# A change to a kernel

A Trainium2 kernel in Tile. Each change is traced through the code before it is run; then its result is given, and at the end why.

## The inputs

From the reference program:

~~~python
D_MODEL = 1024
BATCH = 1
SEQ = 512
DEPTH = 2
D_FF = 2816
MLSTM_HEADS = 4
MLSTM_HEAD_DIM = 64
MLSTM_WIDTH = MLSTM_HEADS * MLSTM_HEAD_DIM
MLSTM_CHUNK = 64
SSM_HEADS = 8
SSM_HEAD_DIM = 64
SSM_WIDTH = SSM_HEADS * SSM_HEAD_DIM
SSM_STATE = 128
SSM_GROUPS = 2
SSM_CONV = 4
SSM_CONV_DIM = SSM_WIDTH + 2 * SSM_GROUPS * SSM_STATE
SSM_CHUNK = 128
DIFF_HEADS = 4
DIFF_QK_DIM = 32
DIFF_V_DIM = 64
DIFF_WIDTH = DIFF_HEADS * DIFF_V_DIM
Q_BLOCK = 128
REL_BUCKETS = 32
REL_MAX_DIST = 128
D_MIX = MLSTM_WIDTH + SSM_WIDTH + DIFF_WIDTH
IN_SPLIT_SIZES = (MLSTM_WIDTH, MLSTM_WIDTH, MLSTM_WIDTH, MLSTM_WIDTH, MLSTM_HEADS, MLSTM_HEADS,
                  SSM_WIDTH, SSM_CONV_DIM, SSM_HEADS,
                  2 * DIFF_HEADS * DIFF_QK_DIM, 2 * DIFF_HEADS * DIFF_QK_DIM, DIFF_WIDTH)
D_IN = sum(IN_SPLIT_SIZES)
NORM_EPS = 1e-6
kernel_name = 'hymba_style_mlstm_ssd_diffattn_macaron'
~~~

The reference program's inputs, by name, type and shape:

~~~text
x: float32 [1, 512, 1024]
ffn1_norm_w: float32 [2, 1024]
ffn1_w_gate: float32 [2, 1024, 2816]
ffn1_w_up: float32 [2, 1024, 2816]
ffn1_w_down: float32 [2, 2816, 1024]
mix_norm_w: float32 [2, 1024]
w_in: float32 [2, 1024, 3344]
mlstm_gate_bias: float32 [2, 2, 4]
mlstm_norm_w: float32 [2, 256]
ssm_conv_w: float32 [2, 4, 1024]
ssm_conv_b: float32 [2, 1024]
ssm_dt_bias: float32 [2, 8]
ssm_A_log: float32 [2, 8]
ssm_D: float32 [2, 8]
ssm_norm_w: float32 [2, 512]
diff_q_norm_w: float32 [2, 2, 32]
diff_k_norm_w: float32 [2, 2, 32]
diff_lambda: float32 [2, 4, 32]
diff_subln_w: float32 [2, 64]
rel_bias: float32 [32, 4]
w_out: float32 [2, 1024, 1024]
ffn2_norm_w: float32 [2, 1024]
ffn2_w_gate: float32 [2, 1024, 2816]
ffn2_w_up: float32 [2, 1024, 2816]
ffn2_w_down: float32 [2, 2816, 1024]
~~~

## The kernel

This version passes the check below.

~~~python
import math
from contextlib import ExitStack, nullcontext
import numpy as np
import concourse.bass as bass
import concourse.tile as tile
from concourse import mybir
from concourse._compat import with_exitstack
F32 = mybir.dt.float32
F32R = mybir.dt.float32r
I32 = mybir.dt.int32
AF = mybir.ActivationFunctionType
ALU = mybir.AluOpType
AX = mybir.AxisListType
PSUM = bass.MemoryType.PSUM
DRAM = bass.MemoryType.DRAM
P = 128
S = 512
NB = S // P
DM = 1024
KD = DM // P
DFF = 2816
KF = DFF // P
DEPTH = 2
EPS = 1e-6
NEG = -1.0e30
NREL = 640
NBIG = 3
CB, RX, HB = 2, 6, 5
WHEN = ((3, 4, 6, 7, 9, 10, 12, 13), (3, 5, 7, 9, 11, 13, 15, 17))
PV_N1, PV_NM, PV_N2, PV_YW, PV_CW, PV_CB, PV_Q, PV_K, PV_N = 0, 8, 16, 24, 32, 64, 72, 73, 74
BC_GB, BC_AL, BC_D, BC_LAM, BC_N = 0, 16, 24, 32, 160
WIN_Q = KD * 272
WIN_Z, WIN_V, WIN_O = WIN_Q + 4096, WIN_Q + 8192, WIN_Q + 10240
CN_ID, CN_TRI, CN_SUF, CN_MSK, CN_N = 0, 128, 256, 384, 512
@with_exitstack
def hybrid_kernel(ctx, tc, aps, phases):
    nc = tc.nc
    pe, act, dve, pool = nc.tensor, nc.scalar, nc.vector, nc.gpsimd
    const = ctx.enter_context(tc.tile_pool(name="const", bufs=1))
    res = ctx.enter_context(tc.tile_pool(name="res", bufs=1))
    hand = ctx.enter_context(tc.tile_pool(name="hand", bufs=1))
    wp = ctx.enter_context(tc.tile_pool(name="wp", bufs=1))
    tp = ctx.enter_context(tc.tile_pool(name="tp", bufs=1))
    acc_pool = ctx.enter_context(tc.tile_pool(name="accp", bufs=3, space=PSUM))
    aux_pool = ctx.enter_context(tc.tile_pool(name="auxp", bufs=3, space=PSUM))
    sum_pool = ctx.enter_context(tc.tile_pool(name="sump", bufs=1, space=PSUM))
    side_pool = ctx.enter_context(tc.tile_pool(name="sidep", bufs=1, space=PSUM))
    dram = ctx.enter_context(tc.tile_pool(name="dram", bufs=1, space=DRAM))
    def acc():
        return acc_pool.tile([P, S], F32, name="acc", tag="acc")
    def aux():
        return aux_pool.tile([P, S], F32, name="aux", tag="aux")
    def side():
        return side_pool.tile([P, S], F32, name="side", tag="side")
    def total():
        return sum_pool.tile([P, S], F32, name="po", tag="po")
    x = [res.tile([P, S], F32, name=f"x{d}") for d in range(KD)]
    sqacc = res.tile([P, S], F32, name="sqacc")
    rsb = res.tile([P, S], F32, name="rsb")
    def handed(n, shape, dtype, name):
        return hand.tile(shape, dtype, name=name, tag=f"a{n}")
    parts = {}
    pv = const.tile([P, DEPTH * PV_N], F32, name="pv")
    cn = const.tile([P, CN_N], F32, name="cn")
    bc = const.tile([P, DEPTH * BC_N], F32, name="bc")
    ident = cn[:, CN_ID:CN_ID + P]
    tri = cn[:, CN_TRI:CN_TRI + P]
    suf = cn[:, CN_SUF:CN_SUF + P]
    ones = const.tile([P, P], F32, name="ones")
    dve.memset(ones, 1.0)
    WPC = 1024
    def load(src, soon=True):
        n = src.shape[1]
        with tc.high_priority() if soon else nullcontext():
            raw = wp.tile([P, WPC], F32, name="raw", tag="raw", bufs=4)
            nc.sync.dma_start(out=raw[:, :n], in_=src)
        return raw
    def split(raw, lo, n, eng=dve):
        with tc.high_priority():
            hi = wp.tile([P, WPC], F32R, name="whi", tag="whi", bufs=3)
            lw = wp.tile([P, WPC], F32R, name="wlo", tag="wlo", bufs=3)
            act.copy(hi[:, :n], raw[:, lo:lo + n])
            eng.tensor_tensor(lw[:, :n], raw[:, lo:lo + n], hi[:, :n].bitcast(F32), ALU.subtract)
        return hi, lw
    def mm3(out, lh, ll, rh, rl, first, last, skip=False):
        pe.matmul(out, lh, rh, start=first, stop=False, skip_group_check=skip)
        pe.matmul(out, lh, rl, start=False, stop=False, skip_group_check=skip)
        pe.matmul(out, ll, rh, start=False, stop=last, skip_group_check=skip)
    def square(d, tmp):
        if d == 0:
            act.activation(sqacc, x[d], AF.Square)
        else:
            sq = tmp()
            act.activation(sq, x[d], AF.Square)
            dve.tensor_tensor(sqacc, sqacc, sq, ALU.add)
    def prep(d, wcol, tmp):
        w = pv[:, wcol + d:wcol + d + 1]
        if d == 0:
            parts["xh"], parts["xl"] = [], []
        if d % 4 == 0:
            h4 = handed(d // 4, [P, 4, S], F32R, "xh4")
            l4 = handed(2 + d // 4, [P, 4, S], F32R, "xl4")
            parts["xh"] += [h4[:, n] for n in range(4)]
            parts["xl"] += [l4[:, n] for n in range(4)]
        xh, xl = parts["xh"][d], parts["xl"][d]
        act.activation(xh, x[d], AF.Copy, scale=w)
        dve.scalar_tensor_tensor(xl, x[d], w, xh.bitcast(F32), ALU.mult, ALU.subtract)
        square(d, tmp)
    def rstd(ssq, n, vq=None, src=None):
        shape = list(ssq.shape)
        w = 1
        for m in shape[1:]:
            w *= m
        v, q = vq or (tp.tile(shape, F32, name="rs_v", tag="rs_v%d" % w), tp.tile(shape, F32, name="rs_q", tag="rs_q%d" % w))
        dve.tensor_scalar(v, ssq if src is None else src, 1.0 / n, EPS, ALU.mult, ALU.add)
        dve.tensor_scalar(ssq.bitcast(I32), v.bitcast(I32), -0.5, float(0x5F3759DF), ALU.mult, ALU.add)
        for _ in range(3):
            dve.tensor_tensor(q, ssq, ssq, ALU.mult)
            dve.scalar_tensor_tensor(q, q, -0.5, v, ALU.mult, ALU.mult)
            dve.scalar_tensor_tensor(ssq, q, 1.5, ssq, ALU.add, ALU.mult)
    def rms_of_x():
        ps = aux()
        for j in range(NB):
            pe.matmul(ps[:, j:j + 1], sqacc[:, j * P:(j + 1) * P], ones[:, 0:1], start=True, stop=True)
        rst = tp.tile([P, NB], F32, name="rst", tag="rst", bufs=2)
        dve.tensor_copy(rst, ps[:, 0:NB])
        rstd(rst, DM)
        return rst
    def spread(rst):
        pb = aux()
        for j in range(NB):
            pe.matmul(pb[:, j * P:(j + 1) * P], rst[:, j:j + 1].broadcast_to([P, P]), ident, start=True, stop=True)
        act.copy(rsb, pb)
    STEPS = (("11", 0, "X"), ("s1", 3, "Y"), ("s2", 4, "X"), ("s4", 2, "Y"), ("s3", 5, "X"), ("12", 1, "Z"), ("22", 6, "X"))
    def ffn(l, which, nxt, first, ctx3):
        wcol = l * PV_N + (PV_N2 if which else PV_N1)
        fp = ctx3.enter_context(tc.tile_pool(name=f"f{l}{which}", bufs=1, reuse_waits="tile"))
        def cbig(name):
            return fp.tile([P, 2, 4, 256], F32, name=name, tag="c", bufs=CB)
        def tmp():
            return fp.tile([P, S], F32, name="sq", tag="sq", bufs=2)
        def loadx(src, soon=True):
            with tc.high_priority() if soon else nullcontext():
                raw = fp.tile([P, WPC], F32, name="rx", tag="rx", bufs=RX)
                nc.sync.dma_start(out=raw, in_=src)
            return raw
        def blocks_of(p):
            w = aps["wgu"][l, which, p]
            soon = not first or p > 1
            r = {"11": loadx(w[0], soon), "s1": loadx(w[2], soon)}
            with tc.high_priority() if soon else nullcontext():
                pool.dma_start(out=r["s1"], in_=w[3], accum_op=ALU.add)
            r["21"] = loadx(w[2], soon)
            r["s4"] = loadx(w[1], soon)
            r["12"] = load(w[1], soon)
            r["22"] = load(w[3], soon)
            return r
        raws0 = {}
        if first:
            with tc.high_priority():
                nc.sync.dma_start(out=pv, in_=aps["pv"])
                for n in range(2):
                    raws0[n] = load(aps["wgu"][l, which, 0, n])
                    for d in range(n, KD, 2):
                        nc.sync.dma_start(out=x[d], in_=aps["xT"][:, d, :])
                nc.sync.dma_start(out=cn, in_=aps["cn"])
                nc.sync.dma_start(out=bc, in_=aps["bc"])
            for d in range(KD):
                prep(d, wcol, tmp)
        xh, xl = parts["xh"], parts["xl"]
        xT = [handed(4 + n, [P, 4, 2, 256], F32R, f"xT{n}") for n in range(3)]
        neg = fp.tile([P, KD], F32, name="neg")
        dve.tensor_scalar(neg, pv[:, wcol:wcol + KD], -1.0, None, ALU.mult)
        t4 = fp.tile([P, 4, 256], F32, name="t4", tag="hh", bufs=HB)
        left, right = slice(0, 256), slice(256, 512)
        hF = {}
        def x_of(f, k):
            if 3 <= f < 6:
                return xT[f - 3][:, k, 0], xT[f - 3][:, k, 1]
            d, t = ((2 * k, left), (2 * k + 1, left), (2 * k + 1, right), None, None, None, (2 * k, right))[f]
            return xh[d][:, t], xl[d][:, t]
        def sums(n):
            for i in range(4):
                a, b = x[2 * i], x[2 * i + 1]
                w0, w1 = pv[:, wcol + 2 * i:wcol + 2 * i + 1], pv[:, wcol + 2 * i + 1:wcol + 2 * i + 2]
                n0, n1 = neg[:, 2 * i:2 * i + 1], neg[:, 2 * i + 1:2 * i + 2]
                if n == 0:
                    d0 = fp.tile([P, 2, 256], F32, name="d0", tag="sn", bufs=4)[:, 0]
                    dve.tensor_tensor(d0, a[:, right], a[:, left], ALU.subtract)
                    act.activation(t4[:, i], d0, AF.Copy, scale=w0)
                    v = t4[:, i]
                elif n == 1:
                    dve.scalar_tensor_tensor(t4[:, i], b[:, right], n1, t4[:, i], ALU.mult, ALU.add)
                    v = t4[:, i]
                else:
                    v = fp.tile([P, 2, 256], F32, name="t3", tag="sn", bufs=4)[:, 0]
                    act.activation(v, b[:, right], AF.Copy, scale=w1)
                    dve.scalar_tensor_tensor(v, a[:, right], n0, v, ALU.mult, ALU.add)
                hi, lo = xT[n][:, i, 0], xT[n][:, i, 1]
                act.copy(hi, v)
                dve.tensor_tensor(lo, v, hi.bitcast(F32), ALU.subtract)
        def last_sum():
            for i in range(4):
                w1 = pv[:, wcol + 2 * i + 1:wcol + 2 * i + 2]
                dve.scalar_tensor_tensor(t4[:, i], x[2 * i + 1][:, left], w1, t4[:, i], ALU.mult, ALU.add)
                hi, lo = x_of(6, i)
                act.copy(hi, t4[:, i])
                dve.tensor_tensor(lo, t4[:, i], hi.bitcast(F32), ALU.subtract)
        def rms():
            ps = side()
            tc.keep_in_program_order(pe.matmul(ps, ones, sqacc, start=True, stop=True))
            rstd(rsb, DM, (tmp(), tmp()), ps)
        def gate_up0(after):
            w = aps["wgu"][l, which, 0]
            c = cbig("c")
            ps = {}
            for n in range(4):
                m, par = divmod(n, 2)
                raw = raws0[n] if n in raws0 else load(w[n], not first)
                hi, lw = split(raw, 0, 1024)
                for s in range(2):
                    if par == 0:
                        ps[s, m] = aux() if m else acc()
                    for k in range(4):
                        cc = slice(s * 512 + k * P, s * 512 + (k + 1) * P)
                        d = 2 * k + par
                        mm3(ps[s, m], hi[:, cc], lw[:, cc], xh[d], xl[d], d == 0, d == KD - 1)
                after(n)
                if par == 1:
                    for s in range(2):
                        dve.tensor_tensor(c[:, s, 2 * m:2 * m + 2].rearrange("p a b -> p (a b)"), ps[s, m], rsb, ALU.mult)
            silu_gate(0, c)
        def gate_up(p, after):
            raws = blocks_of(p)
            c = cbig("c")
            ps, copies = {}, {}
            for n, (name, f, where) in enumerate(STEPS):
                if name in ("s2", "s3"):
                    a, b = (raws["11"], raws["s1"]) if name == "s2" else (raws["11"], raws["21"])
                    with tc.high_priority():
                        raws[name] = fp.tile([P, WPC], F32, name=name, tag="S", bufs=2)
                        dve.tensor_tensor(raws[name], a, b, ALU.subtract)
                        if name == "s2":
                            pool.dma_start(out=raws["s4"], in_=raws["s2"], accum_op=ALU.add)
                hi, lw = split(raws[name], 0, 1024)
                if name in ("11", "s1", "s2"):
                    copies[name] = fp.tile([P, 2, 256], F32, name="sn", tag="sn", bufs=4)
                for s in range(2):
                    new = (s, where) not in ps
                    if new:
                        ps[s, where] = (total() if s and p % 2 else acc()) if where == "X" else aux()
                    out = ps[s, where][:, 0:256]
                    for k in range(4):
                        cc = slice(s * 512 + k * P, s * 512 + (k + 1) * P)
                        mm3(out, hi[:, cc], lw[:, cc], *x_of(f, k), new and k == 0, k == 3, True)
                    if name in copies:
                        act.copy(copies[name][:, s], out)
                    elif name == "s4":
                        dve.tensor_tensor(c[:, s, 1], out, copies["s2"][:, s], ALU.add)
                    elif name == "s3":
                        act.copy(c[:, s, 3], out)
                    elif name == "12":
                        dve.tensor_tensor(c[:, s, 0], out, copies["11"][:, s], ALU.add)
                    else:
                        act.copy(c[:, s, 2], out)
                if name == "s3":
                    dve.tensor_tensor(c[:, :, 3], c[:, :, 3], copies["s1"], ALU.add)
                after(n)
            rb = rsb.rearrange("p (a b) -> p a b", b=256)[:, None].broadcast_to([P, 2, 2, 256])
            g, u = c[:, 0], c[:, 1]
            for t in (g, u):
                tv = t.rearrange("p (m n) t -> p m n t", m=2)
                dve.tensor_tensor(tv, tv, rb, ALU.mult)
            silu_gate(p, c)
        def silu_gate(p, c):
            g, u = c[:, 0], c[:, 1]
            act.activation(g, g, AF.Silu)
            dve.scalar_tensor_tensor(u, g, 0.5, u, ALU.mult, ALU.mult)
            hh = fp.tile([P, 4, 256], F32R, name="hh", tag="hh", bufs=HB)
            hl = fp.tile([P, 4, 256], F32R, name="hl", tag="hl", bufs=HB)
            act.copy(hh, u)
            dve.tensor_tensor(hl, u, hh.bitcast(F32), ALU.subtract)
            hF[p] = [(hh[:, 2 * n:2 * n + 2].rearrange("p a b -> p (a b)"),
                      hl[:, 2 * n:2 * n + 2].rearrange("p a b -> p (a b)")) for n in range(2)]
        def down(c, d, ps):
            fs = range(6 * c, min(6 * c + 6, KF))
            n = len(fs) * P
            raw = load(aps["wd3"][l, which, c, d] if c < 3 else aps["wd2"][l, which, d])
            hi, lw = split(raw, 0, n)
            for i, f in enumerate(fs):
                cc = slice(i * P, (i + 1) * P)
                mm3(ps, hi[:, cc], lw[:, cc], *hF[f // 2][f % 2], i == 0, i == len(fs) - 1)
            dve.tensor_tensor(x[d], ps, x[d], ALU.add)
            if c == 3:
                if nxt is None:
                    nc.sync.dma_start(out=aps["out"][:, d, :], in_=x[d])
                else:
                    prep(d, nxt[1], tmp)
        todo, bias = [], []
        for p in range(KF // 2):
            when = WHEN[p < 9]
            base = 7 * (p % 3)
            def after(n):
                if p == 0:
                    if n == 0:
                        rms()
                    if n < 3:
                        sums(n)
                    if first and n == 3:
                        bias.append(load_bias(lambda tag: fp.tile([P, WPC], F32, name="b" + tag, tag=tag, bufs=HB)))
                    return
                if p == 1 and n == 0:
                    last_sum()
                if first and p == 2 and n == 3:
                    build_bias(*bias[0])
                if first and p in (5, 6, 7, 8) and n == 1:
                    spread_bias(p - 5)
                for _ in range(when.count(base + n)):
                    if todo:
                        down(*todo.pop(0), side())
            gate_up(p, after) if p else gate_up0(after)
            if p % 3 == 2:
                todo += [(p // 3, d) for d in range(KD)]
        while todo:
            down(*todo.pop(0), side())
        for d in range(KD):
            down(3, d, aux() if d % 2 else acc())
    bias_dram = dram.tile([4, P, NREL], F32, name="bias_dram")
    row_dram = dram.tile([DEPTH, 12, S], F32, name="row_dram")
    qk_dram = dram.tile([2, 2, 2, 4, 32, S], F32, name="qk_dram")
    brow_dram = dram.tile([4, NREL], F32, name="brow_dram")
    def load_bias(big):
        oh = big("hh")[0:33, 0:NREL]
        nc.sync.dma_start(out=oh, in_=aps["oh"])
        rb = tp.tile([33, 4], F32, name="rb")
        dve.memset(rb, NEG)
        nc.sync.dma_start(out=rb[0:32], in_=aps["rel_bias"])
        dve.tensor_scalar(rb, rb, -1.0, None, ALU.mult)
        return oh, rb, big("hl")[0:4, 0:NREL]
    def build_bias(oh, rb, row):
        for a, b in ((0, 320), (320, 640)):
            ps = side()
            pe.matmul(ps[0:4, :b - a], rb, oh[:, a:b], start=True, stop=True)
            dve.tensor_copy(row[:, a:b], ps[0:4, :b - a])
        pool.dma_start(out=brow_dram, in_=row)
    def spread_bias(h):
        pool.dma_start(out=bias_dram[h], in_=brow_dram[h:h + 1].broadcast_to([P, NREL]))
    def mixer(l, nxt, ctx2):
        pvl, bcl = l * PV_N, l * BC_N
        mp = ctx2.enter_context(tc.tile_pool(name=f"mx{l}", bufs=1, reuse_waits="tile"))
        xh, xl = parts["xh"], parts["xl"]
        slots = {}
        for first, names in (
            (8, "dv0 dv1 Yd0 Yd1 xs0 xs1 BT0 BT1 CT0 CT1 st0 st1 xd0 xd1 zs0 zs1 zs2 zs3"),
            (0, "mq0 mk0 mq1 mk1 og0 og1 Ym0 Ym1 yh6 yl6"),
            (12, "xs2 xs3 yl2 yl3 yl4 yl5 st2 _ xd2"),
            (12, "yh7 yl7"),
            (22, "hl0 hl1 hl2 hl3"),
            (14, "hl4 hl5 hl6 hl7"),
            (22, "yh0 yl0 yh1 yl1"),
        ):
            for n, name in enumerate(names.split()):
                slots[name] = first + n
        late = {}
        def t2(name):
            n = slots[name]
            if n >= 8:
                return mp.tile([P, S], F32, name=name, tag=f"s{n}")
            tag = "stk" if n >= 4 else "stq"
            if tag not in late:
                late[tag] = t8("late", tag)
            return late[tag][:, n % 4]
        def t8(name, tag):
            at = {"y8": 4, "stq": 5, "stk": 6}.get(tag)
            if at is not None:
                return handed(at, [P, NB, S], F32, name)
            return mp.tile([P, NB, S], F32, name=name, tag=tag)
        def tmp(name, tag, bufs=2):
            return mp.tile([P, S], F32, name=name, tag=tag, bufs=bufs)
        def tmp0():
            return tmp("sq", "t0")
        def big(name):
            return mp.tile([P, 1280], F32, name=name, tag="big", bufs=NBIG)
        def pair(name):
            t = [t2(name + "0"), t2(name + "1")]
            return t, [t[j // 2][:, (j % 2) * 256:(j % 2) * 256 + 256] for j in range(NB)]
        def msplit(raw, lo, n):
            return split(raw, lo, n)
        def token_proj(first, n, mid=None):
            per = 512 // n
            ps = [side() if j == 3 else acc() for j in range(NB // per)]
            out = [ps[j // per][:, (j % per) * n:(j % per) * n + n] for j in range(NB)]
            pk = 4 if n == 256 else 2
            for r in range(0, KD, pk):
                raw = load(aps["win"][l][:, first + r * n:first + (r + pk) * n])
                hi, lw = msplit(raw, 0, pk * n)
                for kk in range(pk):
                    k = r + kk
                    if k == 4 and mid:
                        mid()
                    c = slice(kk * n, (kk + 1) * n)
                    for j in range(NB):
                        t = slice(j * P, (j + 1) * P)
                        mm3(out[j], xh[k][:, t], xl[k][:, t], hi[:, c], lw[:, c],
                            k == 0 and j % per == 0, k == KD - 1 and j % per == per - 1)
            return out
        def feat_proj(i):
            c, r = divmod(i, 2)
            hi, lw = msplit(load(aps["winf"][l, c][:, r * 1024:(r + 1) * 1024]), 0, 1024)
            ps = acc()
            for k in range(KD):
                cc = slice(k * P, (k + 1) * P)
                mm3(ps, hi[:, cc], lw[:, cc], xh[k], xl[k], k == 0, k == KD - 1)
            return ps
        def blocks(ap, n):
            return ap.rearrange("p (j n) -> p j n", n=n)
        rms = {}
        pg = token_proj(0, 272, lambda: rms.update(t=rms_of_x()))
        rst = rms["t"]
        spread(rst)
        rsh = mp.tile([P, NB], F32, name="rsh")
        dve.tensor_scalar(rsh, rst, 0.5, None, ALU.mult)
        _, dv = pair("dv")
        G0 = mp.tile([P, NB, 16], F32, name="G0")
        for j in range(NB):
            act.activation(dv[j], pg[j][:, 0:256], AF.Copy, scale=rst[:, j:j + 1])
            dve.tensor_scalar(G0[:, j, :], pg[j][:, 256:272], rst[:, j:j + 1], None, ALU.mult)
        lv = bc[:, bcl + BC_LAM:bcl + BC_LAM + 128].rearrange("p (a b n) -> p a b n", a=2, b=2)
        lp = mp.tile([P, 2, 32], F32, name="lp")
        dve.tensor_tensor(lp, lv[:, :, 0, :], lv[:, :, 1, :], ALU.mult)
        lam = mp.tile([P, 2], F32, name="lam")
        dve.tensor_reduce(lam, lp, AX.X, ALU.add)
        act.activation(lam, lam, AF.Exp)
        lam_init = 0.8 - 0.6 * math.exp(-0.3 * l)
        dve.scalar_tensor_tensor(lam[:, 0:1], lam[:, 0:1], lam_init, lam[:, 1:2], ALU.add, ALU.subtract)
        lam = lam[:, 0:1]
        yw = mp.tile([P, KD], F32, name="yw")
        dve.tensor_scalar(yw[:, 0:2], pv[:, pvl + PV_YW:pvl + PV_YW + 2], 0.5, None, ALU.mult)
        dve.tensor_copy(yw[:, 2:6], pv[:, pvl + PV_YW + 2:pvl + PV_YW + 6])
        dve.tensor_scalar(yw[:, 6:8], pv[:, pvl + PV_YW + 6:pvl + PV_YW + 8], 1.0 - lam_init, None, ALU.mult)
        qw = mp.tile([P, 1], F32, name="qw")
        dve.tensor_scalar(qw, pv[:, pvl + PV_Q:pvl + PV_Q + 1], -(32.0 ** -0.5), None, ALU.mult)
        kw = pv[:, pvl + PV_K:pvl + PV_K + 1]
        qk = t8("qk", "q8")
        ssq = mp.tile([P, NB, 16], F32, name="ssq")
        for n in range(2):
            pq = token_proj(WIN_Q + 2048 * n, 256)
            for j in range(NB):
                act.activation(qk[:, j, n * 256:(n + 1) * 256], pq[j], AF.Copy, scale=rst[:, j:j + 1])
        for j in range(NB):
            sq = tmp("qsq", "t0")
            act.activation(sq, qk[:, j], AF.Square)
            dve.tensor_reduce(ssq[:, j], blocks(sq, 32), AX.X, ALU.add)
        rstd(ssq, 32)
        for j in range(NB):
            v = blocks(qk[:, j], 32)
            dve.tensor_tensor(v, v, ssq[:, j, :, None].broadcast_to([P, 16, 32]), ALU.mult)
        for i in (0, 2, 1, 3):
            pt = aux()
            for j in range(NB):
                pe.transpose(pt[:, j * P:(j + 1) * P], qk[:, j, i * P:(i + 1) * P], ident)
            w = qw if i < 2 else kw
            hi = t2(f"hl{i}").bitcast(F32R)
            lo = t2(f"hl{4 + i}").bitcast(F32R)
            act.activation(hi, pt, AF.Copy, scale=w)
            dve.scalar_tensor_tensor(lo, pt, w, hi.bitcast(F32), ALU.mult, ALU.subtract)
            for n, part in enumerate((hi, lo)):
                pool.dma_start(out=qk_dram[i // 2, i % 2, n].rearrange("u p c -> (u p) c"), in_=part.bitcast(F32))
        gb = bc[:, bcl + BC_GB:bcl + BC_GB + 16]
        dve.tensor_tensor(G0, G0, gb[:, None, :].broadcast_to([P, NB, 16]), ALU.add)
        zz = G0[:, :, 4:16]
        sh = [P, NB, 12]
        u = mp.tile(sh, F32, name="g_u")
        s2 = mp.tile(sh, F32, name="g_s2")
        ho = mp.tile(sh, F32, name="g_ho")
        act.activation(u, zz, AF.Abs)
        act.activation(u, u, AF.Exp, scale=-1.0)
        dve.tensor_scalar(s2, u, 2.0, None, ALU.add)
        dve.reciprocal(s2, s2)
        dve.tensor_tensor(u, u, s2, ALU.mult)
        dve.tensor_tensor(s2, u, u, ALU.mult)
        dve.tensor_scalar(ho, s2, 1.0 / 15.0, None, ALU.mult)
        for c in (13.0, 11.0, 9.0, 7.0, 5.0, 3.0):
            dve.scalar_tensor_tensor(ho, ho, 1.0 / c, s2, ALU.add, ALU.mult)
        dve.scalar_tensor_tensor(ho, ho, 1.0, u, ALU.add, ALU.mult)
        lfa = mp.tile(sh, F32, name="lfa")
        dt = mp.tile([P, NB, 8], F32, name="dt")
        mn = mp.tile([P, NB, 4], F32, name="g_mn")
        dve.tensor_scalar(mn, G0[:, :, 4:8], 0.0, None, ALU.min)
        dve.scalar_tensor_tensor(lfa[:, :, 0:4], ho[:, :, 0:4], -2.0, mn, ALU.mult, ALU.add)
        dve.tensor_scalar(dt, G0[:, :, 8:16], 0.0, None, ALU.max)
        dve.scalar_tensor_tensor(dt, ho[:, :, 4:12], 2.0, dt, ALU.mult, ALU.add)
        ea8 = mp.tile([P, 8], F32, name="ea8")
        act.activation(ea8, bc[:, bcl + BC_AL:bcl + BC_AL + 8], AF.Exp)
        dve.scalar_tensor_tensor(lfa[:, :, 4:12], dt, -1.0, ea8[:, None, :].broadcast_to([P, NB, 8]), ALU.mult, ALU.mult)
        pc = aux()
        pcv = pc[:, 0:144].rearrange("p (a j n) -> p a j n", a=3, n=12)
        pe.matmul(pcv[:, 0], tri, lfa, start=True, stop=True)
        pe.matmul(pcv[:, 1], suf, lfa, start=True, stop=True)
        pe.matmul(pcv[:, 2], ones, lfa, start=True, stop=True)
        cs = mp.tile([P, 3, NB, 12], F32, name="cs")
        dve.tensor_copy(cs, pcv)
        cum, after, tot = cs[:, 0], cs[:, 1], cs[:, 2]
        pa = aux()
        for j in range(NB):
            pe.transpose(pa[0:8, j * P:(j + 1) * P], cum[:, j, 4:12], ident)
        ar = tmp("ar", "t1")[0:8]
        act.mul(ar, pa[0:8], -1.0)
        pool.dma_start(out=row_dram[l, 4:12], in_=ar)
        nacs = mp.tile([P, NB, 8], F32, name="nacs")
        dve.tensor_scalar(nacs, cum[:, :, 4:12], -1.0, None, ALU.mult)
        eacs = mp.tile([P, NB, 8], F32, name="eacs")
        act.activation(eacs, cum[:, :, 4:12], AF.Exp)
        din = mp.tile([P, NB, 8], F32, name="din")
        dve.tensor_tensor(din, tot[:, :, 4:12], cum[:, :, 4:12], ALU.subtract)
        act.activation(din, din, AF.Exp)
        cdec = mp.tile([P, NB, 8], F32, name="cdec")
        act.activation(cdec, tot[:, :, 4:12], AF.Exp)
        G = mp.tile([P, NB * NB, 4], F32, name="Gm")
        pool.memset(G, 0.0)
        ig = G0[:, :, 0:4]
        dve.tensor_tensor(G[:, 0:16:5], ig, cum[:, :, 0:4], ALU.subtract)
        dve.tensor_tensor(G[:, 1:12:5], ig[:, 0:3], after[:, 0:3, 0:4], ALU.add)
        dve.tensor_tensor(G[:, 2:8:5], G[:, 1:7:5], tot[:, 1:3, 0:4], ALU.add)
        dve.tensor_tensor(G[:, 3:4], G[:, 2:3], tot[:, 2:3, 0:4], ALU.add)
        Ps = mp.tile([P, NB, 4], F32, name="Ps")
        pool.memset(Ps[:, 0], 0.0)
        dve.tensor_copy(Ps[:, 1], tot[:, 0, 0:4])
        dve.tensor_tensor(Ps[:, 2], Ps[:, 1], tot[:, 1, 0:4], ALU.add)
        dve.tensor_tensor(Ps[:, 3], Ps[:, 2], tot[:, 2, 0:4], ALU.add)
        pr = aux()
        for j in range(NB):
            pe.transpose(pr[0:16, j * P:(j + 1) * P], G[:, 4 * j:4 * j + 4, :].rearrange("p a b -> p (a b)"), ident)
        pr2 = aux()
        pe.transpose(pr2[0:16, 0:P], Ps.rearrange("p a b -> p (a b)"), ident)
        ps0 = mp.tile([16, 1], F32, name="ps0")
        dve.tensor_copy(ps0, pr2[0:16, 0:1])
        gr = tmp("gr", "tb", 4)[0:16]
        act.copy(gr, pr[0:16, :])
        mr = tmp("mr", "tb", 4)[0:16]
        dve.tensor_tensor_scan(mr, gr, gr, ps0, ALU.max, ALU.max)
        for b in range(NB):
            pool.dma_start(out=row_dram[l, 0:4, b * P:(b + 1) * P], in_=mr[4 * b:4 * b + 4, b * P:(b + 1) * P])
        pm = aux()
        pmv = pm[:, 0:64].rearrange("p (a n) -> p a n", n=4)
        for j in range(NB):
            pe.transpose(pm[:, j * 16:(j + 1) * 16], mr[:, j * P:(j + 1) * P], ident[0:16, 0:16])
        em = mp.tile([P, NB, 4], F32, name="em")
        dve.tensor_tensor(em, pmv[:, 0:16:5], cum[:, :, 0:4], ALU.add)
        act.activation(em, em, AF.Exp, scale=-1.0)
        Yd2, Yd = pair("Yd")
        steps = [(p, i, h) for p in range(2) for i in range(NB) for h in range(2)]
        at = {}
        def load_pair(p):
            st_ = []
            for n, parts in enumerate(((0, 0, 1), (0, 1, 0))):
                t = t8("st", "stk" if n else "stq")
                for r, part in enumerate(parts):
                    pool.dma_start(out=t[32 * r:32 * r + 32], in_=qk_dram[n, p, part].rearrange("u p c -> p u c"))
                st_.append(t[0:96].bitcast(F32R))
            T = big("T")
            for r in range(2):
                src = bass.AP(tensor=bias_dram.tensor, offset=bias_dram.offset + (2 * p + r) * P * NREL + 127,
                              ap=[[NREL - 1, P], [1, S]])
                pool.dma_start(out=T[:, r * S:(r + 1) * S], in_=src)
            at["st"], at["T"] = st_, T
        def soft(n):
            p, i, h = steps[n]
            w = (i + 1) * P
            if i == 0 and h == 0:
                load_pair(p)
            if h == 0:
                at["sm", p, i] = mp.tile([P, 2, 2], F32, name="sm", tag="sm", bufs=4)
            sm = at["sm", p, i]
            pr_ = []
            for m in range(2):
                lg = aux()
                pe.matmul(lg[:, :w], at["st"][0][:, 2 * h + m, i * P:(i + 1) * P], at["st"][1][:, 2 * h + m, 0:w],
                          start=True, stop=True)
                L = tmp("L", "t0")
                mx = mp.tile([P, 1], F32, name="mx", tag="mx", bufs=4)
                dve.tensor_tensor_reduce(out=L[:, :w], in0=lg[:, :w], in1=at["T"][:, h * S + S - w:h * S + S],
                                         scale=1.0, scalar=3.0e38, op0=ALU.add, op1=ALU.min, accum_out=mx)
                pt = tmp("pt", "tb", 4)
                act.activation(pt[:, :w], L[:, :w], AF.Exp, bias=mx, scale=-1.0, accum_out=sm[:, m, h:h + 1])
                pr_.append(pt)
            ka = mp.tile([P, 1], F32, name="ka", tag="ka", bufs=4)
            dve.reciprocal(ka, sm[:, 1, h:h + 1])
            dve.scalar_tensor_tensor(ka, sm[:, 0, h:h + 1], lam, ka, ALU.mult, ALU.mult)
            dve.scalar_tensor_tensor(pr_[0][:, :w], pr_[1][:, :w], ka, pr_[0][:, :w], ALU.mult, ALU.subtract)
            at["p", n] = pr_[0]
        def turn(n):
            i = steps[n][1]
            w = (i + 1) * P
            pat = aux()
            for j in range(i + 1):
                pe.transpose(pat[:, j * P:(j + 1) * P], at["p", n][:, j * P:(j + 1) * P], ident)
            aT = tmp("aT", "t1")
            act.copy(aT[:, :w], pat[:, :w])
            at["a", n] = aT
        def weigh(n):
            p, i, h = steps[n]
            if i == 0 and h == 0:
                at["po"] = total()
            po = at["po"][:, i * P:(i + 1) * P]
            for j in range(i + 1):
                pe.matmul(po[:, h * 64:(h + 1) * 64], at["a", n][:, j * P:(j + 1) * P],
                          dv[j][:, (2 * p + h) * 64:(2 * p + h + 1) * 64], start=j == 0, stop=j == i)
            if h == 1:
                sm = at["sm", p, i]
                dve.reciprocal(sm[:, 0], sm[:, 0])
                dve.scalar_tensor_tensor(blocks(Yd[i][:, p * P:(p + 1) * P], 64), blocks(po, 64), -1.0,
                                         sm[:, 0, :, None].broadcast_to([P, 2, 64]), ALU.mult, ALU.mult)
        for n in range(len(steps) + 2):
            if n >= 2:
                weigh(n - 2)
            if n < len(steps):
                soft(n)
            if 1 <= n <= len(steps):
                turn(n - 1)
        cwh = mp.tile([P, 40], F32, name="cwh")
        dve.tensor_scalar(cwh, pv[:, pvl + PV_CW:pvl + PV_CW + 40], 0.5, None, ALU.mult)
        def conv(i, name):
            ps = feat_proj(4 + i)
            rw = mp.tile([P, 3 + S], F32, name="rw", tag="rw", bufs=2)
            dve.memset(rw[:, 0:3], 0.0)
            dve.tensor_tensor(rw[:, 3:3 + S], ps, rsb, ALU.mult)
            t = t2(name)
            cw = 4 * i
            act.activation(t, rw[:, 3:3 + S], AF.Identity, scale=cwh[:, cw + 3:cw + 4], bias=cwh[:, 32 + i:33 + i])
            for k in range(3):
                dve.scalar_tensor_tensor(t, rw[:, k:k + S], cwh[:, cw + k:cw + k + 1], t, ALU.mult, ALU.add)
            th = rw[:, 0:S]
            act.activation(th, t, AF.Tanh)
            dve.scalar_tensor_tensor(t, th, 1.0, t, ALU.add, ALU.mult)
            return t
        mask8 = cn[:, None, CN_MSK:CN_MSK + P].broadcast_to([P, 2 * NB, P])
        def over_heads(ap):
            return ap[:, :, None].broadcast_to([P, 8, 64])
        YS = t8("YS", "y8")
        XC = t8("XC", "q8")
        dsk = bc[:, bcl + BC_D:bcl + BC_D + 8]
        def conv_x(i):
            t = conv(i, f"xs{i}")
            pt = side()
            for j in range(NB):
                pe.transpose(pt[:, j * P:(j + 1) * P], t[:, j * P:(j + 1) * P], ident)
            hs = slice(2 * i, 2 * i + 2)
            sh4 = [P, NB, 2, 64]
            def view(ap):
                return ap[:, :, i * P:(i + 1) * P].rearrange("p j (h n) -> p j h n", n=64)
            pv4 = pt.rearrange("p (j h n) -> p j h n", j=NB, n=64)
            dve.tensor_tensor(view(XC), pv4, dt[:, :, hs, None].broadcast_to(sh4), ALU.mult)
            dve.tensor_tensor(view(YS), pv4, dsk[:, None, hs, None].broadcast_to(sh4), ALU.mult)
        for i in range(4):
            conv_x(i)
        BT = [conv(4 + g, f"BT{g}") for g in range(2)]
        CT = [conv(6 + g, f"CT{g}") for g in range(2)]
        for g in range(2):
            pG = (side if g else total)()
            for j in range(NB):
                b = slice(j * P, (j + 1) * P)
                pe.matmul(pG[:, b], BT[g][:, b], CT[g][:, b], start=True, stop=True)
            for pr_i in (2 * g, 2 * g + 1):
                sS = big("sS")
                both = sS[:, 0:2 * S]
                src = row_dram[l, 4 + 2 * pr_i:6 + 2 * pr_i, :].rearrange("(a h) n -> a h n", a=1)
                nc.sync.dma_start(out=blocks(both, P), in_=mask8)
                pool.dma_start(out=both.rearrange("p (h n) -> p h n", n=S), in_=src.broadcast_to([P, 2, S]),
                               accum_op=ALU.add)
                for hh in range(2):
                    D = sS[:, hh * S:(hh + 1) * S]
                    for j in range(NB):
                        b = slice(j * P, (j + 1) * P)
                        act.activation(D[:, b], D[:, b], AF.Exp, bias=nacs[:, j, 2 * pr_i + hh:2 * pr_i + hh + 1],
                                       scale=-1.0)
                    dve.tensor_tensor(D, pG, D, ALU.mult)
                py = aux()
                for j in range(NB):
                    for hh in range(2):
                        h = 2 * pr_i + hh
                        pe.matmul(py[:, j * P + hh * 64:j * P + hh * 64 + 64],
                                  sS[:, hh * S + j * P:hh * S + (j + 1) * P], XC[:, j, h * 64:(h + 1) * 64],
                                  start=True, stop=True)
                v = YS[:, :, pr_i * P:(pr_i + 1) * P]
                dve.tensor_tensor(v, v, blocks(py, P), ALU.add)
        st = None
        for j in range(NB - 1):
            xd = t2(f"xd{j}")
            dve.tensor_tensor(blocks(xd, 64), blocks(XC[:, j], 64), over_heads(din[:, j]), ALU.mult)
            pt = aux()
            for g in range(2):
                pe.transpose(pt[:, g * P:(g + 1) * P], BT[g][:, j * P:(j + 1) * P], ident)
            bt = tmp("bt", "t1")
            act.copy(bt[:, 0:256], pt[:, 0:256])
            pst = aux()
            for g in range(2):
                pe.matmul(pst[:, g * 256:(g + 1) * 256], bt[:, g * P:(g + 1) * P], xd[:, g * 256:(g + 1) * 256],
                          start=True, stop=True)
            t = t2(f"st{j}")
            if j == 0:
                act.copy(t, pst)
            else:
                dve.tensor_tensor(blocks(t, 64), blocks(st, 64), over_heads(cdec[:, j]), ALU.mult)
                dve.tensor_tensor(t, t, pst, ALU.add)
            st = t
            b = slice((j + 1) * P, (j + 2) * P)
            pf = aux()
            for g in range(2):
                c = slice(g * 256, (g + 1) * 256)
                pe.matmul(pf[:, c], CT[g][:, b], st[:, c], start=True, stop=True)
            yo = tmp("yo", "tb", 4)
            dve.tensor_tensor(blocks(yo, 64), blocks(pf, 64), over_heads(eacs[:, j + 1]), ALU.mult)
            dve.tensor_tensor(YS[:, j + 1], YS[:, j + 1], yo, ALU.add)
        def head_norm(Y2, name):
            r = mp.tile([P, 16], F32, name=name, tag="hn", bufs=2)
            for a in range(2):
                q = tmp("hsq", "t0")
                act.activation(q, Y2[a], AF.Square)
                dve.tensor_reduce(r[:, a * 8:a * 8 + 8], blocks(q, 64), AX.X, ALU.add)
            rstd(r, 64)
            for a in range(2):
                v = blocks(Y2[a], 64)
                dve.tensor_tensor(v, v, r[:, a * 8:a * 8 + 8, None].broadcast_to([P, 8, 64]), ALU.mult)
        yh, yl = [None] * KD, [None] * KD
        def transpose_out(k, src, hi=None):
            pt = aux()
            for j in range(NB):
                pe.transpose(pt[:, j * P:(j + 1) * P], src(j), ident)
            hi = t2(f"yh{k}") if hi is None else hi
            lo = t2(f"yl{k}")
            act.activation(hi.bitcast(F32R), pt, AF.Copy, scale=yw[:, k:k + 1])
            dve.scalar_tensor_tensor(lo.bitcast(F32R), pt, yw[:, k:k + 1], hi, ALU.mult, ALU.subtract)
            yh[k], yl[k] = hi.bitcast(F32R), lo.bitcast(F32R)
        head_norm(Yd2, "ndif")
        for k in (6, 7):
            transpose_out(k, lambda j: Yd[j][:, (k - 6) * P:(k - 5) * P])
        ysq = mp.tile([P, NB, 2], F32, name="ysq")
        zs = [t2(f"zs{j}") for j in range(NB)]
        for n in range(2):
            pz = token_proj(WIN_Z + 2048 * n, 256)
            for j in range(NB):
                z = zs[j][:, n * 256:(n + 1) * 256]
                zt = mp.tile([P, 3 + S], F32, name="zt", tag="rw", bufs=2)[:, 0:256]
                act.activation(zt, pz[j], AF.Tanh, scale=rsh[:, j:j + 1])
                act.activation(z, pz[j], AF.Copy, scale=rsh[:, j:j + 1])
                dve.scalar_tensor_tensor(z, zt, 1.0, z, ALU.add, ALU.mult)
        for j in range(NB):
            dve.tensor_tensor(YS[:, j], YS[:, j], zs[j], ALU.mult)
            for g in range(2):
                sq = tmp("ysqt", "t0")
                act.activation(sq[:, 0:256], YS[:, j, g * 256:(g + 1) * 256], AF.Square, accum_out=ysq[:, j, g:g + 1])
        rstd(ysq, 256)
        for j in range(NB):
            for g in range(2):
                c = slice(g * 256, (g + 1) * 256)
                dve.tensor_scalar(YS[:, j, c], YS[:, j, c], ysq[:, j, g:g + 1], None, ALU.mult)
        y8 = t8("yh2", "q8")
        for k in (2, 3, 4, 5):
            transpose_out(k, lambda j: YS[:, j, (k - 2) * P:(k - 1) * P], y8[:, k - 2])
        off = (512, 896, 1152)
        def at_(j, n):
            c = j * P if n == j else off[j] + (n - j - 1) * P
            return slice(c, c + P)
        Ym2, Ym = pair("Ym")
        wD = [None] * 4
        def decay(h):
            mb = mp.tile([P, S], F32, name="row", tag="row", bufs=2)
            nc.sync.dma_start(out=mb, in_=row_dram[l, h:h + 1, :].broadcast_to([P, S]))
            D = big("D")
            nc.sync.dma_start(out=blocks(D[:, 0:S], P), in_=cn[:, None, CN_MSK:CN_MSK + P].broadcast_to([P, NB, P]))
            pool.dma_start(out=D[:, 0:S], in_=row_dram[l, h:h + 1, :].broadcast_to([P, S]), accum_op=ALU.add)
            for j in range(NB):
                for n in range(j, NB):
                    act.activation(D[:, at_(j, n)], D[:, at_(j, n)] if n == j else mb[:, n * P:(n + 1) * P],
                                   AF.Exp, bias=G[:, 4 * j + n, h:h + 1], scale=-1.0)
            wD[h] = D
        def scores(h):
            hp = slice((h % 2) * 64, (h % 2) * 64 + 64)
            D = wD[h]
            for j in range(NB):
                n = (NB - j) * P
                sp = (total, side)[j % 2]()
                pe.matmul(sp[:, :n], mk[h // 2][hp, j * P:(j + 1) * P], mq[h // 2][hp, j * P:S], start=True, stop=True)
                dve.tensor_tensor(D[:, at_(j, j)], sp[:, :P], D[:, at_(j, j)], ALU.mult)
                if n > P:
                    t = slice(off[j], off[j] + n - P)
                    dve.tensor_tensor(D[:, t], sp[:, P:n], D[:, t], ALU.mult)
        def value(h):
            D = wD[h]
            pn = aux()
            pnv = pn[:, 0:260].rearrange("p (a n) -> p a n", n=65)
            for n in range(NB):
                for j in range(n + 1):
                    pe.matmul(pnv[:, n, :], D[:, at_(j, n)], V[:, j, h, :],
                              start=j == 0, stop=j == n)
            dn = mp.tile([P, NB], F32, name="dn", tag="dn", bufs=2)
            act.activation(dn, pnv[:, :, 64], AF.Abs)
            dve.tensor_tensor(dn, dn, em[:, :, h], ALU.max)
            dve.reciprocal(dn, dn)
            for a in range(2):
                c = slice(2 * a, 2 * a + 2)
                dve.tensor_tensor(blocks(Ym2[a], 256)[:, :, h * 64:(h + 1) * 64], pnv[:, c, 0:64],
                                  dn[:, c, None].broadcast_to([P, 2, 64]), ALU.mult)
        mq, mk = [], []
        decay(0)
        decay(1)
        for i in range(2):
            ps = feat_proj(2 * i)
            t = t2(f"mq{i}")
            dve.tensor_tensor(t, ps, rsb, ALU.mult)
            mq.append(t)
            ps = feat_proj(2 * i + 1)
            t = t2(f"mk{i}")
            dve.scalar_tensor_tensor(t, ps, 64.0 ** -0.5, rsb, ALU.mult, ALU.mult)
            mk.append(t)
        scores(0)
        scores(1)
        pv_ = token_proj(WIN_V, 256)
        V = mp.tile([P, NB, 4, 65], F32, name="V")
        for j in range(NB):
            pool.memset(V[:, j, :, 64:65], 1.0)
            act.activation(V[:, j, :, 0:64], blocks(pv_[j], 64), AF.Copy, scale=rst[:, j:j + 1])
        value(0)
        decay(2)
        scores(2)
        value(1)
        decay(3)
        scores(3)
        value(2)
        value(3)
        po_ = token_proj(WIN_O, 256)
        og2, og = pair("og")
        for j in range(NB):
            act.activation(og[j], po_[j], AF.Tanh, scale=rsh[:, j:j + 1])
        order = (6, 7, 2, 3, 4, 5, 0, 1)
        wo = {}
        def w_out(d, ns):
            if d not in wo:
                raw = load(aps["wout"][l, d // 2][:, d % 2 * 1024:(d % 2 + 1) * 1024])
                wo[d] = split(raw, 0, 1024) + (aux() if d % 2 else acc(),)
            hi, lw, ps = wo[d]
            for n in ns:
                k = order[n]
                cc = slice(k * P, (k + 1) * P)
                mm3(ps, hi[:, cc], lw[:, cc], yh[k], yl[k], n == 0, n == KD - 1)
            if n == KD - 1:
                dve.tensor_tensor(x[d], ps, x[d], ALU.add)
                if nxt is None:
                    nc.sync.dma_start(out=aps["out"][:, d, :], in_=x[d])
                else:
                    prep(d, nxt[1], tmp0)
        for d in range(2):
            w_out(d, range(6))
        head_norm(Ym2, "nml")
        for a in range(2):
            dve.scalar_tensor_tensor(Ym2[a], og2[a], 1.0, Ym2[a], ALU.add, ALU.mult)
        for k in (0, 1):
            transpose_out(k, lambda j: Ym[j][:, k * P:(k + 1) * P])
        for d in range(2):
            w_out(d, range(6, 8))
        for d in range(2, KD):
            w_out(d, range(8))
    wcols = {"f1": PV_N1, "mx": PV_NM, "f2": PV_N2}
    for n, (kind, l) in enumerate(phases):
        nxt = None
        if n + 1 < len(phases):
            nxt = phases[n + 1][0], phases[n + 1][1] * PV_N + wcols[phases[n + 1][0]]
        with ExitStack() as ctx2:
            if kind == "mx":
                mixer(l, nxt, ctx2)
            else:
                ffn(l, 0 if kind == "f1" else 1, nxt, n == 0, ctx2)
PHASES = [(kind, l) for l in range(DEPTH) for kind in ("f1", "mx", "f2")]
def _bucket_rows():
    rel = 511 - np.arange(NREL)
    n = np.maximum(rel, 0)
    nf = np.maximum(n, 1).astype(np.float32)
    large = 16 + (np.log(nf / np.float32(16)) / np.float32(math.log(128 / 16)) * np.float32(16)).astype(np.int32)
    b = np.where(n < 16, n, np.minimum(large, 31))
    oh = np.zeros((33, NREL), np.float32)
    for u in range(NREL):
        oh[b[u] if rel[u] >= 0 else 32, u] = 1.0
    return oh
def _constants():
    cn = np.zeros((P, CN_N), np.float32)
    i = np.arange(P)
    cn[:, CN_ID:CN_ID + P] = np.eye(P)
    cn[:, CN_TRI:CN_TRI + P] = i[:, None] <= i[None, :]
    cn[:, CN_SUF:CN_SUF + P] = i[:, None] > i[None, :]
    cn[:, CN_MSK:CN_MSK + P] = np.where(i[:, None] <= i[None, :], 0.0, -NEG)
    return cn
def layout(inp):
    a = {k: np.asarray(v) for k, v in inp.items()}
    L = DEPTH
    f = np.ascontiguousarray
    out = {}
    out["xT"] = f(a["x"][0].T.reshape(KD, P, S).transpose(1, 0, 2))
    def cols(w, n):
        k = w.shape[1] // P
        return w.reshape(L, k, P, n, P).transpose(0, 3, 2, 1, 4)
    def pairs(w, n):
        k = w.shape[1] // P
        c = cols(w, n).reshape(L, n // 2, 2, P, k // 2, 2, P)
        return c.transpose(0, 1, 2, 5, 3, 4, 6).reshape(L, n // 2, 4, P, k // 2, P)
    gu = np.stack([np.stack([pairs(a[f"ffn{i}_w_{n}"], KF) for n in ("gate", "up")], axis=4) for i in (1, 2)], axis=1)
    out["wgu"] = f(gu.reshape(L, 2, KF // 2, 4, P, 1024))
    dn = np.stack([cols(a[f"ffn{i}_w_down"], KD) for i in (1, 2)], axis=1)
    d3 = dn[:, :, :, :, :18].reshape(L, 2, KD, P, 3, 768).transpose(0, 1, 4, 2, 3, 5)
    out["wd3"] = f(d3)
    out["wd2"] = f(dn[:, :, :, :, 18:].reshape(L, 2, KD, P, 512))
    wo = cols(a["w_out"], KD)
    out["wout"] = f(wo.reshape(L, 4, 2, P, 1024).transpose(0, 1, 3, 2, 4).reshape(L, 4, P, 2048))
    wi = a["w_in"]
    o = dict(mq=0, mk=256, mv=512, mo=768, mi=1024, mf=1028, z=1032, xs=1544, B=2056, C=2312, dt=2568,
             dq=2576, dk=2832, dv=3088)
    def sl(n, w):
        return wi[:, :, o[n]:o[n] + w]
    groups = [[sl("dv", 256), sl("mi", 4), sl("mf", 4), sl("dt", 8)], [sl("dq", 256)], [sl("dk", 256)],
              [sl("z", 512)[..., :256]], [sl("z", 512)[..., 256:]], [sl("mv", 256)], [sl("mo", 256)]]
    win = [np.concatenate(g, axis=2).reshape(L, KD, P, -1).transpose(0, 2, 1, 3).reshape(L, P, -1) for g in groups]
    win = f(np.concatenate(win, axis=2))
    out["win"] = win
    q, k = sl("mq", 256), sl("mk", 256)
    wf = np.concatenate([q[..., :128], k[..., :128], q[..., 128:], k[..., 128:], sl("xs", 512), sl("B", 256), sl("C", 256)], axis=2)
    wf = cols(wf, 12).reshape(L, 6, 2, P, 1024).transpose(0, 1, 3, 2, 4)
    out["winf"] = f(wf.reshape(L, 6, P, 2048))
    pv = np.zeros((P, L, PV_N), np.float32)
    bc = np.zeros((L, BC_N), np.float32)
    for l in range(L):
        pv[:, l, PV_N1:PV_N1 + 8] = a["ffn1_norm_w"][l].reshape(8, P).T
        pv[:, l, PV_NM:PV_NM + 8] = a["mix_norm_w"][l].reshape(8, P).T
        pv[:, l, PV_N2:PV_N2 + 8] = a["ffn2_norm_w"][l].reshape(8, P).T
        yw = np.concatenate([a["mlstm_norm_w"][l], a["ssm_norm_w"][l]] + [a["diff_subln_w"][l]] * 4)
        pv[:, l, PV_YW:PV_YW + 8] = yw.reshape(8, P).T
        pv[:, l, PV_CW:PV_CW + 32] = a["ssm_conv_w"][l].reshape(4, 8, P).transpose(2, 1, 0).reshape(P, 32)
        pv[:, l, PV_CB:PV_CB + 8] = a["ssm_conv_b"][l].reshape(8, P).T
        pv[:, l, PV_Q] = np.concatenate([a["diff_q_norm_w"][l].reshape(64)] * 2)
        pv[:, l, PV_K] = np.concatenate([a["diff_k_norm_w"][l].reshape(64)] * 2)
        bc[l, BC_GB:BC_GB + 8] = a["mlstm_gate_bias"][l].reshape(8)
        bc[l, BC_GB + 8:BC_GB + 16] = a["ssm_dt_bias"][l]
        bc[l, BC_AL:BC_AL + 8] = a["ssm_A_log"][l]
        bc[l, BC_D:BC_D + 8] = a["ssm_D"][l]
        bc[l, BC_LAM:BC_LAM + 128] = a["diff_lambda"][l].reshape(128)
    out["pv"] = f(pv.reshape(P, L * PV_N))
    out["bc"] = f(np.broadcast_to(bc.reshape(1, L * BC_N), (P, L * BC_N)))
    out["cn"] = _constants()
    out["oh"] = _bucket_rows()
    out["rel_bias"] = f(a["rel_bias"])
    return out
def kernel(**inputs):
    import concourse.bacc as bacc
    from concourse.bass_utils import run_bass_kernel_spmd
    arrays = layout(inputs)
    nc = bacc.Bacc("TRN2", target_bir_lowering=False, num_devices=1, dynamic_dma_scratch_size=2048)
    aps = {}
    for name, v in arrays.items():
        aps[name] = nc.dram_tensor(name, v.shape, mybir.dt.from_np(v.dtype), kind="ExternalInput").ap()
    aps["out"] = nc.dram_tensor("out", (P, KD, S), F32, kind="ExternalOutput").ap()
    with tile.TileContext(nc) as tc:
        hybrid_kernel(tc, aps, PHASES)
    r = run_bass_kernel_spmd(nc, [arrays], core_ids=[0])
    y = r.results[0]["out"]
    return np.ascontiguousarray(y.transpose(2, 1, 0).reshape(1, S, DM))
~~~

## The check

Each version is built for the chip and then run in the instruction-level simulator with its race detector on. The run must end, and the outputs must be finite and agree with the reference within bounds. A version can fail by a data race, a semaphore race, a deadlock, NaN or inf, wrong values, a read of memory that it has not written, or a refusal by the build. The simulator fills memory that was never written with NaN and refuses most reads of bytes that still belong to an earlier tile. Tile gives a tile its slot at its first write; tiles of one tag take their slots in the order in which the code first writes them, while other ready work may be reordered; a deadlock over slots is found when the kernel is built.

## Change 1, to the kernel above

~~~diff
--- before.py
+++ after.py
@@ -106,13 +106,13 @@
         act.activation(xh, x[d], AF.Copy, scale=w)
         dve.scalar_tensor_tensor(xl, x[d], w, xh.bitcast(F32), ALU.mult, ALU.subtract)
         square(d, tmp)
-    def rstd(ssq, n, vq=None, src=None):
+    def rstd(ssq, n):
         shape = list(ssq.shape)
         w = 1
         for m in shape[1:]:
             w *= m
-        v, q = vq or (tp.tile(shape, F32, name="rs_v", tag="rs_v%d" % w), tp.tile(shape, F32, name="rs_q", tag="rs_q%d" % w))
-        dve.tensor_scalar(v, ssq if src is None else src, 1.0 / n, EPS, ALU.mult, ALU.add)
+        v, q = (tp.tile(shape, F32, name="rs_v", tag="rs_v%d" % w), tp.tile(shape, F32, name="rs_q", tag="rs_q%d" % w))
+        dve.tensor_scalar(v, ssq, 1.0 / n, EPS, ALU.mult, ALU.add)
         dve.tensor_scalar(ssq.bitcast(I32), v.bitcast(I32), -0.5, float(0x5F3759DF), ALU.mult, ALU.add)
         for _ in range(3):
             dve.tensor_tensor(q, ssq, ssq, ALU.mult)
@@ -206,17 +206,14 @@
                 hi, lo = x_of(6, i)
                 act.copy(hi, t4[:, i])
                 dve.tensor_tensor(lo, t4[:, i], hi.bitcast(F32), ALU.subtract)
-        def rms():
-            ps = side()
-            tc.keep_in_program_order(pe.matmul(ps, ones, sqacc, start=True, stop=True))
-            rstd(rsb, DM, (tmp(), tmp()), ps)
+        rst = {}
         def gate_up0(after):
             w = aps["wgu"][l, which, 0]
             c = cbig("c")
             ps = {}
             for n in range(4):
                 m, par = divmod(n, 2)
-                raw = raws0[n] if n in raws0 else load(w[n], not first)
+                raw = raws0[n] if n in raws0 else (load if n < 2 else loadx)(w[n], not first)
                 hi, lw = split(raw, 0, 1024)
                 for s in range(2):
                     if par == 0:
@@ -226,9 +223,9 @@
                         d = 2 * k + par
                         mm3(ps[s, m], hi[:, cc], lw[:, cc], xh[d], xl[d], d == 0, d == KD - 1)
                 after(n)
-                if par == 1:
-                    for s in range(2):
-                        dve.tensor_tensor(c[:, s, 2 * m:2 * m + 2].rearrange("p a b -> p (a b)"), ps[s, m], rsb, ALU.mult)
+            for m in range(2):
+                for s in range(2):
+                    dve.tensor_tensor(c[:, s, 2 * m:2 * m + 2].rearrange("p a b -> p (a b)"), ps[s, m], rsb, ALU.mult)
             silu_gate(0, c)
         def gate_up(p, after):
             raws = blocks_of(p)
@@ -303,7 +300,10 @@
             def after(n):
                 if p == 0:
                     if n == 0:
-                        rms()
+                        with tc.high_priority():
+                            rst["t"] = rms_of_x()
+                    if n == 2:
+                        spread(rst["t"])
                     if n < 3:
                         sums(n)
                     if first and n == 3:
~~~

### Trace

1. The diff, hunk by hunk.
 - `rstd` loses `vq` and `src`. Scratch always comes from `tp`, tags `rs_v%d` and `rs_q%d`, and the source is `ssq` itself.
 - `rms()` is removed. It used one `side()` bank, one [128,128]x[128,512] matmul with `tc.keep_in_program_order`, and two `sq` tiles. `rst = {}` replaces it.
 - In `gate_up0`, blocks n = 2 and 3 load through `loadx` (tag `rx`, 6 slots) instead of `load` (tag `raw`, 4 slots).
 - The four PSUM evictions by `rsb` move from after n = 1 and n = 3 to after the whole n loop.
 - `after` for p = 0 runs `rms_of_x()` at n = 0 under high priority, and `spread(rst["t"])` at n = 2. These touch `aux` tiles, the `rst` tag in `tp` and `rsb`.

2. Callers of `rstd`. The remaining calls are `rstd(rst, DM)`, `rstd(ssq, 32)`, `rstd(r, 64)` and `rstd(ysq, 256)`. None passes `vq` or `src`, and the only call that did was in the removed `rms()`. For `rst`, the shape is [128,4], so w = 4 and the tags are `rs_v4` and `rs_q4`, which the mixer already creates. `v` is written from `ssq` before `ssq.bitcast(I32)` overwrites it, and `q` is written by `tensor_tensor(q, ssq, ssq)` before it is read. Closed, with no new tag and no growth.

3. Names. `ffn` binds `rst = {}` before `gate_up0(after)` runs, and `after` reads it as a closure. At n = 0 it stores `"t"` and at n = 2 it reads it, both with p = 0. The local `rst` inside `rms_of_x` and the one in `mixer` are separate names. `rms_of_x`, `spread` and `loadx` are all defined before the calls. In `after`, `n == 2` runs `spread` and then `sums(2)`. Closed.

4. Does the new route give the same `rsb`? The old one was ones.T @ sqacc, giving each column's sum on all partitions. The new one, for j = 0, has `ps[:, 0:1]` = sqacc[:, 0:128].T @ ones[:, 0:1], so partition t holds the sum for token t. The last trip, j = 3, covers tokens 384 to 511. After `rstd(rst, DM)`, `spread` computes for j the product of `rst[:, j:j+1].broadcast_to([P, P])` transposed with `ident`: out[m, n] = sum over k of rst[k, j] * I[k, n] = rst[n, j]. Columns j*128 to j*128+127 therefore hold the token factors on every partition. `act.copy(rsb, pb)` writes all 512 columns. Operands are fp32 on both sides. The value is the same up to rounding.

5. Accumulation bits. Each column matmul in `ps` has start=True and stop=True. The Trainium skill's page on PSUM says the first flag clears bits over the whole bank, not data, so column 0's sum survives the start at column 1. Nothing in that bank accumulates across matmuls. The same holds for the four 128-column writes into `pb`. These lie in banks other than the four gate and up banks, so a matmul hoisted by high priority between two of `mm3`'s steps cannot clear their bits. The removed `keep_in_program_order` therefore guarded no accumulation group.

6. Who writes the inputs first? `sqacc` is written by `square(0..7)` in `prep`, either in the `first` block or in the previous phase's last matmuls and evictions. High priority does not drop a data dependency; `ones` is memset at the start. `ident` is in `cn`, whose DMA is issued in the `first` block before any `spread`. Is `rst` complete before `spread`? Its last write is in `rstd`, which the code puts before `spread`, and Tile tracks that read. In the first phase this is a new early read of `cn`, closed by `nc.sync.dma_start(out=cn, in_=aps["cn"])`.

7. PSUM slots, `aux` (3), phase p = 0. First writes in code order: A1 = `ps` of `rms_of_x`; A2 = `ps[0,1]`; A3 = `ps[1,1]`; A4 = `pb`. A1 is released by `dve.tensor_copy(rst, ps[:, 0:NB])`. A2 and A3 stay until the final evictions. A4 then needs A1's slot. Could that be a cycle? A1's release needs only `sqacc`; A4's release needs only `act.copy(rsb, pb)`. The evictions of A2 and A3 need `rsb`, which needs A4, which needs only A1. No cycle, although three slots are exactly enough.

8. `acc` (3): `ps[0,0]` and `ps[1,0]` are now held through n = 3. No other `acc` is requested in p = 0. In p = 1, s = 0 takes the third `acc`, and s = 1 takes `total()` because p is odd. Its Y tiles are A5 and A6. A5 can take A4's slot after the copy, and A6 waits for the p = 0 evictions, earlier in code and dependent on nothing in p = 1. p = 2 takes two `acc` slots freed by those evictions. `side` loses one user. Totals remain 3+3+1+1 = 8 banks.

9. `rx` slots. p = 0 takes R0, R1; p = 1 takes R2 to R5 for `11`, `s1`, `21`, `s4`; p = 2's four tiles take slots that these six free: R0 and R1 are released by the splits of n = 2 and 3, and p = 1's by their splits and the subtractions in `s2` and `s3`. Every blocker is released by code that stands earlier. In a middle trip such as p = 5, four tiles against six slots rotate as before. `raw` gets two fewer users. Is the shape right? `w[n]` is [128,1024], and `out=raw` is [128, WPC] = [128,1024]; `split(raw, 0, 1024)` reads exactly what was written.

10. Pool turnover. In later phases the `rx` writes at p = 0 may reuse bytes of the preceding mixer's pool. The pool is opened with `reuse_waits="tile"`; how the waits are placed is the builder's. These two loads have no data dependency on later work, and the weights for the old phase stand earlier in code. No line shows a cycle here.

11. `c` and `rsb`. `c` (2 slots) is first written later, still before p = 1's `c`. All four [128,512] ranges `c[:, s, 2m:2m+2]` are written before `silu_gate(0, c)` reads them. The evictions come after `spread` in code, so they read the new `rsb`, not the previous phase's. Old readers of `rsb` in the mixer precede the copy as a tracked write-after-read. Each `tensor_tensor` has one PSUM input, which is legal.

12. `rst` has bufs=2: the first ffn takes one, the mixer the other, the next ffn the first again. Its readers (`spread`) were earlier in code. `rs_v4` and `rs_q4` have one slot each, with short lives. `sq` loses two users and gains no slots, so SBUF does not grow. `sqacc` is next rewritten by `square(0)` in the last part of the ffn, after the tracked matmul reads.

13. Weighing: the data flow, PSUM occupancy and slot rotation all close, with no growth in SBUF. The riskiest new access is `pb` in `aux`, taken while two of the three banks are held until `rsb` exists; it is closed by `dve.tensor_copy(rst, ps[:, 0:NB])`, which frees the third. The residual risk is the scheduler's treatment of the early `rx` loads at the pool change. A pass is forecast.

Verdict before the run: it passes the check (chance of passing: 90 in 100).

### Result

The version passed the check. It also gave the right result on a Trainium2 chip.

## Why change 1 passed

A near version read memory that it had not written, or went out of bounds:

~~~text
RuntimeError: Attempt to read data for sbuf tensor rsb_93 (id: 15) accessed memory that's uninitialized
~~~

From that version to this one:

~~~diff
--- before.py
+++ after.py
@@ -224,7 +224,7 @@
                         mm3(ps[s, m], hi[:, cc], lw[:, cc], xh[d], xl[d], d == 0, d == KD - 1)
                 after(n)
-                if par == 1:
-                    for s in range(2):
-                        dve.tensor_tensor(c[:, s, 2 * m:2 * m + 2].rearrange("p a b -> p (a b)"), ps[s, m], rsb, ALU.mult)
+            for m in range(2):
+                for s in range(2):
+                    dve.tensor_tensor(c[:, s, 2 * m:2 * m + 2].rearrange("p a b -> p (a b)"), ps[s, m], rsb, ALU.mult)
             silu_gate(0, c)
         def gate_up(p, after):
~~~

The place that could most easily have broken is the order of the evictions against the first write of `rsb`. `rsb` is now written by `act.copy(rsb, pb)` inside `spread(rst["t"])`, which `after` calls at `n == 2`.

The near version still evicted under `if par == 1:`. Its first eviction falls at n = 1, m = 0, one trip before `spread`. In the first phase nothing has written `rsb` by then, so `ps[s, m], rsb, ALU.mult` reads unwritten bytes. That matches the message for `rsb_93`. The message names the tensor but not the instruction. The two versions differ only in where these evictions stand, and the ones at n = 1 are the only reads of `rsb` coded before its first write.

In this version both `for m in range(2):` and its inner loop stand after the whole n loop. All four evictions therefore follow `spread` in code, and Tile orders them behind its write. The old kernel was safe with the early eviction because `rms()` wrote `rsb` at n = 0.

The deciding rule comes from the code and the message: a dependency is taken from accesses in code order, so a read coded before the first write has no producer to wait for. Holding the two `acc` banks longer makes no cycle. `dve.tensor_copy(rst, ps[:, 0:NB])` frees the third `aux` slot for `pb`.

The trace in hindsight. Step 11 decided it: "The evictions come after `spread` in code, so they read the new `rsb`". Step 7 closed the slot question that goes with it: `ps` of `rms_of_x`, two gate and up banks, then `pb`, on three slots. Step 13 ranked `pb` in `aux` as the riskiest access, while the near version's run shows the weaker point to be the eviction order. Step 10 rested on how the builder places pool waits, which is not printed. The pass and the chip result settle that doubt for this version.

To carry over. When a change moves the first write of a shared tile to a later trip of a loop, find every read of that tile in earlier trips and check that it moves behind the write, starting with the first phase, where no older value exists.
